# A change to a kernel

A Trainium2 kernel in Tile for eight cores. Each change is traced through the code before it is run; then its result is given, and at the end why.

## The inputs

From the reference program:

~~~python
D_MODEL = 1024
BATCH = 1
SEQ = 256
DEPTH = 1
D_RNN = 1024
RG_BLOCKS = 4
RG_BW = D_RNN // RG_BLOCKS
CONV_W = 4
RG_C = 8.0
N_HEADS = 16
N_KV = 4
HEAD_DIM = 64
HPG = N_HEADS // N_KV
CMP_LEN = 32
CMP_STRIDE = 16
CMP_HID = 256
SEL_LEN = 64
SEL_TOPN = 16
WINDOW = 512
Q_BLK = 64
D_FF = -(-8 * D_MODEL // (3 * 256)) * 256
EPS = 1e-6
FORCE_SCORE = 1e6
Q_W = N_HEADS * HEAD_DIM
KV_W = N_KV * HEAD_DIM
IN_SPLITS = (D_RNN, D_RNN, Q_W, KV_W, KV_W, KV_W, KV_W, KV_W, KV_W, 3 * N_HEADS, 2 * D_MODEL)
D_IN = sum(IN_SPLITS)
kernel_name = "hawk_nsa_parallel_gated_hybrid"
_drawn_inputs = setup_float32
def setup_float32(seed: int = 0) -> dict:
    key = jax.random.key(0)
    ks = jax.random.split(key, 32)
    f32 = jnp.float32
    L = DEPTH
    def nrm(k, shape, fan_in):
        return jax.random.normal(k, shape, f32) * (fan_in ** -0.5)
    a0 = jax.random.uniform(ks[8], (L, D_RNN), f32, 0.9, 0.999)
    return {
        "x": jax.random.normal(ks[0], (BATCH, SEQ, D_MODEL), f32),
        "norm1": 1.0 + 0.02 * jax.random.normal(ks[1], (L, D_MODEL), f32),
        "w_in": nrm(ks[2], (L, D_MODEL, D_IN), D_MODEL),
        "conv_w": nrm(ks[3], (L, CONV_W, D_RNN), CONV_W),
        "conv_b": 0.01 * jax.random.normal(ks[4], (L, D_RNN), f32),
        "rg_wa": nrm(ks[5], (L, RG_BLOCKS, RG_BW, RG_BW), RG_BW),
        "rg_ba": 0.01 * jax.random.normal(ks[6], (L, D_RNN), f32),
        "rg_wi": nrm(ks[7], (L, RG_BLOCKS, RG_BW, RG_BW), RG_BW),
        "rg_bi": 0.01 * jax.random.normal(ks[9], (L, D_RNN), f32),
        "rg_lambda": jnp.log(a0) - jnp.log1p(-a0),
        "q_norm": 1.0 + 0.02 * jax.random.normal(ks[10], (L, HEAD_DIM), f32),
        "k_norm": 1.0 + 0.02 * jax.random.normal(ks[11], (L, 3, HEAD_DIM), f32),
        "cmp_pos_k": 0.02 * jax.random.normal(ks[12], (L, CMP_LEN, HEAD_DIM), f32),
        "cmp_pos_v": 0.02 * jax.random.normal(ks[13], (L, CMP_LEN, HEAD_DIM), f32),
        "cmp_k_w1": nrm(ks[14], (L, CMP_LEN * HEAD_DIM, CMP_HID), CMP_LEN * HEAD_DIM),
        "cmp_k_w2": nrm(ks[15], (L, CMP_HID, HEAD_DIM), CMP_HID),
        "cmp_v_w1": nrm(ks[16], (L, CMP_LEN * HEAD_DIM, CMP_HID), CMP_LEN * HEAD_DIM),
        "cmp_v_w2": nrm(ks[17], (L, CMP_HID, HEAD_DIM), CMP_HID),
        "w_rg_out": nrm(ks[18], (L, D_RNN, D_MODEL), D_RNN),
        "w_nsa_out": nrm(ks[19], (L, Q_W, D_MODEL), Q_W),
        "w_o": nrm(ks[20], (L, D_MODEL, D_MODEL), D_MODEL),
        "norm2": 1.0 + 0.02 * jax.random.normal(ks[21], (L, D_MODEL), f32),
        "w_gate": nrm(ks[22], (L, D_MODEL, D_FF), D_MODEL),
        "w_up": nrm(ks[23], (L, D_MODEL, D_FF), D_MODEL),
        "w_down": nrm(ks[24], (L, D_FF, D_MODEL), D_FF),
    }
def setup_float32(seed=0):
    import zlib
    import numpy as np
    out = dict(_drawn_inputs(seed))
    spreads = {}
    factors = {'norm1': 6.776,
     'conv_b': 7.174,
     'rg_ba': 38.505,
     'rg_bi': 34.521,
     'q_norm': 8.0,
     'k_norm': 8.0,
     'cmp_pos_k': 41.208,
     'cmp_pos_v': 64.0,
     'norm2': 13.037}
    for name, (base, spread) in spreads.items():
        noise = np.random.default_rng([zlib.crc32(name.encode()), seed]).standard_normal(out[name].shape)
        drawn = base * np.exp(spread * noise) if base else spread * noise
        out[name] = __import__('jax').numpy.asarray(drawn.astype(out[name].dtype))
    for name, factor in factors.items():
        out[name] = (out[name] * factor).astype(out[name].dtype)
    return out
def setup_inputs():
    return {k: jnp.asarray(v).astype(jnp.bfloat16) for k, v in setup_float32(0).items()}
~~~

## The kernel

This version passes the check below. Parts that the changes do not touch are left out, as marked.

~~~python
import contextlib
import concourse.bass as bass
from concourse import mybir
from concourse.masks import make_identity
F32 = mybir.dt.float32
BF = mybir.dt.bfloat16
ALU = mybir.AluOpType
ACTF = mybir.ActivationFunctionType
AX = mybir.AxisListType
C8 = ("core_a", "core_b", "hbm")
C4 = ("core_a", "core_b")
GROUPS = [list(range(8))]
def input_shard_spec():
    return {
        "conv_w": (None, None, C4),
        "conv_b": (None, C4),
        "rg_wa": (None, C4, None, "hbm"),
        "rg_wi": (None, C4, None, "hbm"),
        "rg_ba": (None, C8),
        "rg_bi": (None, C8),
        "rg_lambda": (None, C8),
        "w_rg_out": (None, C8, None),
        "w_nsa_out": (None, C8, None),
# ... lines 24 to 27 left out
def kernel(tc, ins, outs):
    nc = tc.nc
    V, S, G, T, SP = nc.vector, nc.scalar, nc.gpsimd, nc.tensor, nc.sync
    x, w_in, out = ins["x"], ins["w_in"][0], outs[0]
    with (
        tc.sbuf_pool(name="cst", bufs=1) as cst,
        tc.sbuf_pool(name="wts", bufs=1) as wts,
        tc.sbuf_pool(name="act", bufs=1) as act,
        tc.sbuf_pool(name="tmp", bufs=2) as tmp,
# ... lines 37 to 39 left out
        tc.psum_pool(name="pc", bufs=1) as pool_c,
        contextlib.ExitStack() as stack,
    ):
        def ps(shape, dt=F32, name="p", tag="a"):
            pool = {"a": pool_a, "s": pool_s, "r": pool_r, "c": pool_c}[tag]
            return pool.tile(shape, dt, name=name, tag=tag)
        order = contextlib.ExitStack()
# ... lines 47 to 53 stand in the diff
        S.dma_start(out=xin[:, 1], in_=x[0, 128:256])
        S.dma_start(out=prow1[:], in_=ins["norm1"][0].rearrange("(k p) -> k p", p=128))
        S.dma_start(out=lamc[:], in_=ins["rg_lambda"][0].rearrange("(p o) -> p o", o=1))
        sp_pid = SP.snap(SP.partition_id())
        sp_grp = SP.snap(sp_pid // 2)
        ident = cst.tile([128, 128], BF, name="ident")
# ... lines 60 to 66 stand in the diff
        V.memset(wz[:], 0.0)
        def preload(func, after, name):
            d = cst.tile([128, 1], F32, name=name)
            S.activation(out=d[:], in_=after, func=func, scale=0.0, bias=1.0)
        def warm(n, tag="r"):
            p = ps([128, 512], name="pwarm", tag=tag)
# ... lines 73 to 87 stand in the diff
        w_nat = wts.tile([128, 8, 304], BF, name="w_nat")
        w_rx = wts.tile([128, 8, 256], BF, name="w_rx")
        w_ry = wts.tile([128, 8, 128], BF, name="w_ry")
# ... lines 91 to 120 stand in the diff
        w_o = wts.tile([128, 8, 1024], BF, name="w_o")
        SP.dma_start(out=w_o[:, 0:4], in_=ins["w_o"][0, 0:512].rearrange("(k p) n -> p k n", p=128))
        SP.dma_start(out=w_o[:, 4:8], in_=ins["w_o"][0, 512:1024].rearrange("(k p) n -> p k n", p=128))
        w_g = wts.tile([128, 8, 352], BF, name="w_g")
        SP.dma_start(out=w_g[:], in_=ins["w_gate"][0].rearrange("(k p) n -> p k n", p=128))
        w_u = wts.tile([128, 8, 352], BF, name="w_u")
        SP.dma_start(out=w_u[:], in_=ins["w_up"][0].rearrange("(k p) n -> p k n", p=128))
        w_d = wts.tile([128, 3, 1024], BF, name="w_d")
        SP.dma_start(out=w_d[:, 0:2, :], in_=ins["w_down"][0, 0:256].rearrange("(k p) n -> p k n", p=128))
        SP.dma_start(out=w_d[0:96, 2, :], in_=ins["w_down"][0, 256:352])
        mhalf = cst.tile([128, 8], F32, name="mhalf")
        V.memset(mhalf[:], -0.5)
        qz = act.tile([128, 4, 256], BF, name="qz")
        V.memset(qz[:], 0.0)
        perm = cst.tile([128, 128], BF, name="perm")
        V.tensor_copy(perm[:, 0:64], ident[:, 64:128])
        V.tensor_copy(perm[:, 64:128], ident[:, 0:64])
        bones = cst.tile([128, 2], BF, name="bones")
        V.memset(bones[:], 0.0)
        V.memset(bones[0:64, 0:1], 1.0)
        V.memset(bones[64:128, 1:2], 1.0)
        mask = cst.tile([128, 128], BF, name="mask")
# ... lines 143 to 149 stand in the diff
        S.activation(out=sq[:], in_=xin[:, 0, :], func=ACTF.Square, accum_out=ssx[:, 0:1])
        pTs = [ps([128, 2, 256], BF, name="pT", tag=t) for t in "sssr"]
        def x_trans(i):
            for k in range(8):
                T.transpose(pTs[k // 2][:, k % 2, i * 128:(i + 1) * 128], xin[:, i, k * 128:(k + 1) * 128], ident[:])
        def pT(k):
            return pTs[k // 2][:, k % 2, :]
# ... lines 157 to 168 stand in the diff
        eqk = act.tile([128, 2], F32, name="eqk")
        V.tensor_scalar(out=eqk[:], in0=ssx[:], scalar1=1e-6, scalar2=None, op0=ALU.mult)
        hT = act.tile([128, 8, 256], BF, name="hT")
        hL = act.tile([128, 8, 256], BF, name="hL")
        def projT(w, name, lo=False, tag="a"):
            p = ps([128, 256], name=name, tag=tag)
            for k in range(8):
                T.matmul(p[:], lhsT=w(k), rhs=hT[:, k, :], start=(k == 0), stop=(k == 7 and not lo))
            if lo:
# ... lines 178 to 205 stand in the diff
        ident2 = cst.tile([128, 32], BF, name="ident2")
        g2h = cst.tile([128, 8], F32, name="g2h")
        cm01 = cst.tile([128, 2, 2, 15], F32, name="cm01")
        cmb = cst.tile([128, 2, 2, 15], F32, name="cmb")
# ... lines 210 to 245 stand in the diff
            pqs = ps([128, 256], name="pqs")
            T.matmul(pqs[:], lhsT=perm[:], rhs=qz[:, 0, :], start=True, stop=False)
            T.matmul(pqs[:], lhsT=perm[:], rhs=qz[:, 3, :], start=False, stop=True)
            V.tensor_copy(qz[64:128, 1, :], pqs[64:128, :])
            S.copy(qz[0:64, 2, :], pqs[0:64, :])
        def q_rms():
            prq = ps([128, 4], name="prq")
            for i in range(2):
                T.matmul(prq[:, 2 * i:2 * i + 2], lhsT=qsq[:, i * 128:(i + 1) * 128], rhs=bones[:], start=True, stop=True)
            for i in range(2):
                V.tensor_scalar(out=rq0[:, 2 * i:2 * i + 2], in0=prq[:, 2 * i:2 * i + 2], scalar1=1.0 / 64,
                                scalar2=eqk[:, i:i + 1], op0=ALU.mult, op1=ALU.add)
        kT = act.tile([128, 256], BF, name="kT")
        vN = act.tile([128, 2, 128], BF, name="vN")
        gth = act.tile([128, 2, 48], F32, name="gth")
        ssk = act.tile([128, 4], F32, name="ssk")
        rk = act.tile([128, 4], F32, name="rk")
        gt = act.tile([128, 2, 3, 2], F32, name="gt")
        pns = []
        def nat(i):
            p = ps([128, 304], name="pnat", tag="s")
            for k in range(8):
                T.matmul(p[:], lhsT=hT[:, k, i * 128:(i + 1) * 128], rhs=w_nat[:, k, :], start=(k == 0), stop=False)
            for k in range(8):
                T.matmul(p[:, 0:128], lhsT=hL[:, k, i * 128:(i + 1) * 128], rhs=w_nat[:, k, 0:128], start=False, stop=(k == 7))
# ... lines 271 to 289 stand in the diff
            pk = ps([128, 256], BF, name="pk", tag="s")
            for i in range(2):
                T.transpose(pk[:, i * 128:(i + 1) * 128], kns[i][:], ident[:])
            V.tensor_scalar(out=kT[:], in0=pk[:], scalar1=gk[:, 0:1], scalar2=None, op0=ALU.mult)
        def gates():
            for i in range(2):
                V.tensor_scalar(out=gt[:, i], in0=gth[:, i, :].rearrange("p (b h) -> p b h", b=3)[:, :, bass.ds(v_pid * 2, 2)],
                                scalar1=0.5, scalar2=0.5, op0=ALU.mult, op1=ALU.add)
# ... lines 298 to 306 left out
        def scores():
            s0 = ps([128, 4, 128], name="s0", tag="s")
            sps.append(s0)
            for c in range(4):
                T.matmul(s0[:, c, :], lhsT=qz[:, c, 0:128], rhs=kT[:, 0:128], start=True, stop=False)
                T.matmul(s0[:, c, :], lhsT=ident[:], rhs=mask[:], start=False, stop=True)
            for h in range(2):
                s = ps([128, 2, 256], name="s1", tag="s")
                sps.append(s)
                for a in range(2):
                    T.matmul(s[:, a, :], lhsT=qz[:, 2 * h + a, 128:256], rhs=kT[:], start=True, stop=False)
                    T.matmul(s[:, a, 128:256], lhsT=ident[:], rhs=mask[:], start=False, stop=True)
        def smax(i, h):
            V.reduce_max(out=mx[:, i, 2 * h:2 * h + (4 if i == 0 else 2)], in_=sps[i + h][:], axis=AX.X)
            for g in ((0, 1) if i == 0 else (h,)):
                V.tensor_scalar(out=nb[:, i, 2 * g:2 * g + 2], in0=mx[:, i, 2 * g:2 * g + 2], scalar1=rq[:, i, g:g + 1],
                                scalar2=-1.0, op0=ALU.mult, op1=ALU.mult)
        def sexp(i, h):
            for a in range(2):
                c = 2 * h + a
                src = sps[0][:, c, :] if i == 0 else sps[1 + h][:, a, :]
                dst = P0[:, c, :] if i == 0 else P1[:, c, :]
                S.activation(out=dst, in_=src, func=ACTF.Exp, scale=rq[:, i, h:h + 1], bias=nb[:, i, c:c + 1],
                             accum_out=sums[:, i, c:c + 1])
# ... lines 331 to 339 left out
        def ptrans(i, h):
            if i == 0:
                pt0 = ps([128, 4, 128], BF, name="pt0", tag="s")
                for c in range(4):
                    T.transpose(pt0[:, c, :], P0[:, c, :], ident[:])
                V.tensor_copy(PT0[:], pt0[:])
            else:
                pt1 = ps([128, 2, 2, 128], BF, name="pt1", tag="s")
                for a in range(2):
                    for b in range(2):
                        T.transpose(pt1[:, a, b, :], P1[:, 2 * h + a, b * 128:(b + 1) * 128], ident[:])
                V.tensor_copy(PT1[:, 2 * h:2 * h + 2], pt1[:])
        xr = act.tile([128, 2, 256], BF, name="xr")
# ... lines 353 to 358 left out
        hs = act.tile([128, 256], F32, name="hs")
        zy = act.tile([128, 256], F32, name="zy")
        y2 = act.tile([128, 256], F32, name="y2")
# ... lines 362 to 386 stand in the diff
                                   in1=xr[:, bass.ds(v_half, 1), :].rearrange("p o t -> p (o t)"), op0=ALU.add, op1=ALU.mult)
        def rg_sqrt():
            S.activation(out=m2[:], in_=m2[:], func=ACTF.Sqrt)
            preload(ACTF.Exp, m2[:, 1:2], "dm2")
        def rg_scan():
            V.memset(m2[:, 0:1], 1.0)
            V.tensor_tensor(out=u[:], in0=u[:], in1=m2[:], op=ALU.mult)
            V.tensor_tensor_scan(out=hs[:], data0=av[:], data1=u[:], initial=0.0, op0=ALU.mult, op1=ALU.add)
        SQC = 0.044715 ** 0.5
        GC = 0.7978845608028654
        def rg_y():
            p = projT(lambda k: w_ry[:, k, :], "pry", tag="r")
            V.tensor_tensor(out=zy[:], in0=p[:], in1=Rb[:], op=ALU.mult)
            S.activation(out=y2[:], in_=zy[:], func=ACTF.Square, scale=SQC)
            V.scalar_tensor_tensor(out=y2[:], in0=y2[:], scalar=1.0, in1=zy[:], op0=ALU.add, op1=ALU.mult)
        def rg_y2():
            S.activation(out=y2[:], in_=y2[:], func=ACTF.Tanh, scale=GC)
            V.scalar_tensor_tensor(out=zy[:], in0=y2[:], scalar=1.0, in1=zy[:], op0=ALU.add, op1=ALU.mult)
        def rg_u():
            V.scalar_tensor_tensor(out=ua[:], in0=zy[:], scalar=0.25, in1=hs[:], op0=ALU.mult, op1=ALU.mult)
        def out_proj(w, act_in, dst, tags):
            for n2 in range(4):
                p = ps([128, 2, 256], name="po", tag=tags[n2])
                for n in range(2):
                    T.matmul(p[:, n, :], lhsT=w[:, (2 * n2 + n) * 128:(2 * n2 + n + 1) * 128], rhs=act_in, start=True, stop=True)
                if n2 % 2 == 0:
                    V.tensor_copy(dst[:, 2 * n2:2 * n2 + 2, :], p[:])
                else:
                    S.copy(dst[:, 2 * n2:2 * n2 + 2, :], p[:])
        ya = act.tile([128, 8, 256], BF, name="ya")
# ... lines 417 to 423 stand in the diff
        sc = cb[:, 256:316].rearrange("p (a b c) -> p a b c", a=2, b=2)
        hidx = act.tile([128, 2, 2, 15], F32, name="hidx")
        hid2 = act.tile([128, 2, 2, 15], F32, name="hid2")
# ... lines 427 to 433 left out
        def strided(ap, hf):
            a0 = ap[:, hf:hf + 1]
            return bass.AP(a0.tensor, a0.offset, [list(a0.ap[0]), [2, 16], [16, 15]])
        cps = []
        def cmp_z(m):
            p = projT(lambda k: w_kv[:, k, m:m + 2].rearrange("p a b -> p (a b)"), "pkc")
            cps.append(p)
        def cmp_blk(m):
            for hf in range(2):
                p = cps[(m + hf) % 2]
                r = slice(64 * hf, 64 * hf + 64)
                V.tensor_tensor(out=blk[r, m, :, 0:15], in0=strided(p[r, :], hf), in1=strided(Rb[r, :], hf), op=ALU.mult)
        def cmp_hid(m):
            for c in range(2):
                for j in range(16):
                    T.matmul(hidps[:, m, c, :], lhsT=w_c1[:, m, j, c * 128:(c + 1) * 128], rhs=blk[:, m, j, :],
                             start=(j == 0), stop=(j == 15))
        def cmp_gelu(m):
            hx, h2_ = hidx[:, m], hid2[:, m]
            V.tensor_copy(hx, hidps[:, m, :, 15:16].to_broadcast([128, 2, 15]))
            V.tensor_tensor(out=hx, in0=hidps[:, m, :, 0:15], in1=hx, op=ALU.add)
            S.activation(out=h2_, in_=hx, func=ACTF.Square, scale=SQC)
        def cmp_gelu2(m):
            hx, h2_ = hidx[:, m], hid2[:, m]
            V.scalar_tensor_tensor(out=h2_, in0=h2_, scalar=1.0, in1=hx, op0=ALU.add, op1=ALU.mult)
            S.activation(out=h2_, in_=h2_, func=ACTF.Tanh, scale=GC)
            V.scalar_tensor_tensor(out=hidb[:, m], in0=h2_, scalar=1.0, in1=hx, op0=ALU.add, op1=ALU.mult)
        def cmp_w2(m):
            for c in range(2):
                T.matmul(pc2[0:15, m, :], lhsT=hidb[:, m, c, :], rhs=w_c2[:, m, c, :], start=(c == 0), stop=(c == 1))
            if m == 1:
                V.tensor_scalar(out=vc[0:15, :], in0=pc2[0:15, 1, :], scalar1=0.5, scalar2=None, op0=ALU.mult)
# ... lines 466 to 470 left out
        def cmp_s():
            T.matmul(pkt, lhsT=kcn[0:15, :], rhs=ident[0:15, 0:15], start=True, stop=True)
            V.tensor_scalar(out=kcT[0:64, :], in0=pkt, scalar1=gk[0:64, 1:2], scalar2=None, op0=ALU.mult)
            for i in range(2):
                for h in range(2):
                    T.matmul(sc[:, i, h, :], lhsT=qz[:, 2 * h, i * 128:(i + 1) * 128], rhs=kcT[:], start=True, stop=True)
        def b15(ap):
            return ap.unsqueeze(2).to_broadcast([128, 4, 15])
        def cmp_sm():
            V.tensor_tensor(out=e4[:], in0=sc.rearrange("p a b c -> p (a b) c"), in1=b15(rq[:].rearrange("p a b -> p (a b)")), op=ALU.mult)
            V.tensor_tensor(out=e4[:], in0=e4[:], in1=cmb[:].rearrange("p a b c -> p (a b) c"), op=ALU.add)
            V.reduce_max(out=st4[:], in_=e4[:], axis=AX.X)
            V.tensor_tensor(out=e4[:], in0=e4[:], in1=b15(st4[:]), op=ALU.subtract)
            S.activation(out=e4[:], in_=e4[:], func=ACTF.Exp)
        def cmp_sm2():
            V.tensor_tensor(out=e4[:], in0=e4[:], in1=cm01[:].rearrange("p a b c -> p (a b) c"), op=ALU.mult)
            V.reduce_sum(out=st5[:], in_=e4[:], axis=AX.X)
            V.tensor_scalar(out=st5[:], in0=st5[:], scalar1=1e-30, scalar2=None, op0=ALU.max)
            V.reciprocal(st5[:], st5[:])
            V.tensor_tensor(out=st5[:].rearrange("p (i h) -> p i h", i=2), in0=st5[:].rearrange("p (i h) -> p i h", i=2),
                            in1=gt[:, :, 0, :], op=ALU.mult)
            V.tensor_tensor(out=pcn[:, :, 0:15], in0=e4[:], in1=b15(st5[:]), op=ALU.mult)
        def cmp_pt():
            pct = ps([16, 4, 128], name="pct")
            for c in range(4):
                T.matmul(pct[:, c, :], lhsT=pcn[:, c, :], rhs=ident[:], start=True, stop=True)
            V.tensor_copy(pcT[0:16], pct[:])
        oT = act.tile([128, 256], BF, name="oT")
        ovs = []
        def pv_main():
            po = ps([128, 2, 128], name="pov")
            ovs.append(po)
# ... lines 503 to 512 left out
            V.tensor_copy(oT[:], po[:].rearrange("p a b -> p (a b)"))
# ... lines 514 to 516 left out
        def mg(m):
            p = projT(lambda k: w_mg[:, k, m, :], "pmg")
            V.tensor_tensor(out=mgz[:, m, :], in0=p[:], in1=Rb[:], op=ALU.mult)
            S.activation(out=mgt[:, m, :], in_=mgz[:, m, :], func=ACTF.Tanh, scale=0.5)
# ... lines 521 to 525 left out
        dsts = [ya_r, mg_r, yb_r, h2r, Rn, x1c, *yd_r, *fr]
        cc = stack.enter_context(tc.collective(replica_groups=GROUPS, shared_outs=[d[:] for d in dsts], sems=len(dsts)))
        def xchg(dst, src, **pat):
# ... lines 529 to 562 stand in the diff
        G.memset(pcn[:], 0.0)
        G.memset(cm01[:], 1.0)
        for i in range(2):
            for h in range(2):
                G.affine_select(out=cm01[:, i, h, :], in_=cm01[:, i, h, :], compare_op=ALU.is_ge, fill=0.0,
                                base=128 * i - 31, pattern=[[-16, 15]], channel_multiplier=1)
        G.tensor_scalar(out=cmb[:], in0=cm01[:], scalar1=-1.0, scalar2=1e30, op0=ALU.add, op1=ALU.mult)
        G.tensor_scalar(out=ident2[:], in0=ident[:, 0:32], scalar1=2.0, scalar2=None, op0=ALU.mult)
        smax(0, 0)
        order.close()
        sexp(0, 0)
# ... lines 574 to 623 stand in the diff
        T.transpose(ppg[:], prow2[:], ident[0:8, 0:8])
        V.tensor_scalar(out=g2h[:], in0=ppg[:], scalar1=0.5, scalar2=None, op0=ALU.mult)
        order.enter_context(tc.manual_schedule(engines={mybir.EngineType.PE}))
        def sum8(src, tag):
            p = ps([128, 256], name="psum8", tag=tag)
            for r in range(8):
                T.matmul(p[:], lhsT=ident[:], rhs=src[:, r].rearrange("p a b -> p (a b)"), start=(r == 0), stop=(r == 7))
            return p
        preload(ACTF.Sqrt, yb[:, 7, 255:256], "dm3")
        t1 = act.tile([128, 8, 32], F32, name="t1")
        t2 = act.tile([128, 8, 32], F32, name="t2")
        tT = act.tile([128, 8, 32], BF, name="tT")
        p = sum8(ya_r, "a")
# ... lines 637 to 651 stand in the diff
        x1q = act.tile([128, 8, 32], BF, name="x1q")
        S.activation(out=x1q[:], in_=px1[:], func=ACTF.Square, scale=0.5)
        pn2 = ps([128, 32], name="pn2", tag="a")
        for k in range(8):
            T.matmul(pn2[:], lhsT=ones[:], rhs=x1q[:, k, :], start=(k == 0), stop=(k == 7))
        warm(8)
        r2 = act.tile([128, 2, 32], F32, name="r2")
        V.tensor_scalar(out=r2[:, 0, :], in0=pn2[:], scalar1=1.0 / 1024, scalar2=1e-6, op0=ALU.mult, op1=ALU.add)
        S.activation(out=r2[:, 0, :], in_=r2[:, 0, :], func=ACTF.Sqrt)
        preload(ACTF.Silu, r2[:, 0, 0:1], "dm4")
# ... lines 662 to 664 left out
        V.tensor_scalar(out=x1b[:], in0=px1[:], scalar1=0.5, scalar2=None, op0=ALU.mult)
        xchg(x1c, x1b[:], rearrange="R p S t -> S p R t")
        ff = act.tile([128, 3, 256], BF, name="ff")
        Rf = Rn[:].rearrange("p a b -> p (a b)")
        for f in range(3):
            m = 128 if f < 2 else 96
            pg = ps([128, 256], name="pgt", tag="a")
            pu = ps([128, 256], name="put", tag="r")
            for w, pp in ((w_g, pg), (w_u, pu)):
                for k in range(8):
                    T.matmul(pp[0:m, :], lhsT=w[:, k, f * 128:f * 128 + m], rhs=h2r[:, k].rearrange("p a b -> p (a b)"),
                             start=(k == 0), stop=(k == 7))
            sg = tmp.tile([128, 256], F32, name="sg")
# ... lines 678 to 700 stand in the diff
                     start=True, stop=False)
            for r in range(8):
                T.matmul(pf[:], lhsT=ident[:], rhs=yd_r[i][:, r, :], start=False, stop=(r == 7))
            V.tensor_copy(fo[i][:], pf[:])
            xchg(fr[i], fo[i][:], repeat="R p c -> S p R c")
            (SP if i == 0 else S).dma_start(out=out[0, i * 128:(i + 1) * 128, :], in_=fr[i][:].rearrange("p a b -> p (a b)"))
        order.close()
~~~

## The check

Each version is built for the chip and then run in the instruction-level simulator with its race detector on. The run must end, and the outputs must be finite and agree with the reference within bounds. A version can fail by a data race, a semaphore race, a deadlock, NaN or inf, wrong values, a read of memory that it has not written, or a refusal by the build. The simulator fills memory that was never written with NaN and refuses most reads of bytes that still belong to an earlier tile. Tile gives a tile its slot at its first write; tiles of one tag take their slots in the order in which the code first writes them, while other ready work may be reordered; a deadlock over slots is found when the kernel is built.

## Change 1, to the kernel above

~~~diff
--- before.py
+++ after.py
@@ -47,7 +47,8 @@
         order.enter_context(tc.manual_schedule())
         xin = act.tile([128, 2, 1024], BF, name="xin")
         prow1 = cst.tile([8, 128], BF, name="prow1")
-        prow = cst.tile([64, 128], BF, name="prow")
+        prowA = cst.tile([12, 128], BF, name="prowA")
+        prowB = cst.tile([36, 128], BF, name="prowB")
         prow2 = cst.tile([8, 128], BF, name="prow2")
         lamc = cst.tile([128, 1], BF, name="lamc")
         SP.dma_start(out=xin[:, 0], in_=x[0, 0:128])
@@ -60,7 +61,7 @@
         make_identity(nc, ident[:])
         one1 = cst.tile([128, 2], F32, name="one1")
         V.memset(one1[:], 1.0)
-        V.memset(prow[:], 0.0)
+        V.memset(prowB[:], 0.0)
         ones = cst.tile([128, 128], BF, name="ones")
         V.memset(ones[:], 1.0)
         wz = cst.tile([128, 512], BF, name="wz")
@@ -73,15 +74,12 @@
             for _ in range(n):
                 T.matmul(p[:], lhsT=ones[:], rhs=wz[:], start=True, stop=True)
         preload(ACTF.Softplus, one1[:, 0:1], "dm0")
-        for dst, src in ((prow[29:30, 0:64], ins["q_norm"][:, :]), (prow[29:30, 64:128], ins["q_norm"][:, :]),
-                         (prow[30:31, :], ins["k_norm"][0, 1:3].rearrange("(o a) d -> o (a d)", o=1)),
-                         (prow[31:32, 0:64], ins["k_norm"][:, 0]),
-                         (prow[32:48, :], ins["cmp_pos_k"][0].rearrange("(j l) d -> j (l d)", l=2)),
-                         (prow[48:64, :], ins["cmp_pos_v"][0].rearrange("(j l) d -> j (l d)", l=2)),
-                         (prow[16:24, :], ins["conv_w"][0].rearrange("w (h p) -> (w h) p", p=128)),
-                         (prow[24:26, :], ins["conv_b"][0].rearrange("(h p) -> h p", p=128)),
-                         (prow[26:27, :], ins["rg_ba"][:, :]), (prow[27:28, :], ins["rg_bi"][:, :]),
-                         (prow2[:], ins["norm2"][0].rearrange("(k p) -> k p", p=128))):
+        for dst, src in ((prowA[0:8, :], ins["conv_w"][0].rearrange("w (h p) -> (w h) p", p=128)),
+                         (prowA[8:10, :], ins["conv_b"][0].rearrange("(h p) -> h p", p=128)),
+                         (prowA[10:11, :], ins["rg_ba"][:, :]), (prowA[11:12, :], ins["rg_bi"][:, :]),
+                         (prowB[0:1, 0:64], ins["q_norm"][:, :]), (prowB[0:1, 64:128], ins["q_norm"][:, :]),
+                         (prowB[1:2, :], ins["k_norm"][0, 1:3].rearrange("(o a) d -> o (a d)", o=1)),
+                         (prowB[2:3, 0:64], ins["k_norm"][:, 0])):
             G.dma_start(out=dst, in_=src)
         wi = w_in.rearrange("(k p) n -> p k n", p=128)
         w_q = wts.tile([128, 8, 128], BF, name="w_q")
@@ -91,30 +89,30 @@
         w_kv = wts.tile([128, 8, 3, 64], BF, name="w_kv")
         w_mg = wts.tile([128, 8, 2, 128], BF, name="w_mg")
         KV0 = 3072
+        w_c1 = wts.tile([128, 2, 16, 256], BF, name="w_c1")
+        w_c2 = wts.tile([128, 2, 2, 64], BF, name="w_c2")
+        w_a = wts.tile([128, 2, 2, 128], BF, name="w_a")
+        w_ro = wts.tile([128, 1024], BF, name="w_ro")
+        w_no = wts.tile([128, 1024], BF, name="w_no")
         SP.dma_start(out=w_q[:], in_=wi[:, :, bass.ds(sp_pid * 128 + 2048, 128)])
+        SP.dma_start(out=w_rx[:], in_=wi[:, :, bass.ds(sp_grp * 256, 256)])
+        SP.dma_start(out=w_a[:, 0], in_=ins["rg_wa"][0, 0].rearrange("(k p) n -> p k n", p=128))
+        SP.dma_start(out=w_a[:, 1], in_=ins["rg_wi"][0, 0].rearrange("(k p) n -> p k n", p=128))
         for dst, src in ((0, 2), (1, 4), (2, 3), (3, 5)):
             SP.dma_start(out=w_nat[:, :, dst * 64:(dst + 1) * 64],
                          in_=wi[:, :, bass.ds(sp_grp * 64 + (KV0 + src * 256), 64)])
         SP.dma_start(out=w_nat[:, :, 256:304], in_=wi[:, :, 4608:4656])
         for m in range(2):
             SP.dma_start(out=w_kv[:, :, m, :], in_=wi[:, :, bass.ds(sp_grp * 64 + (KV0 + m * 256), 64)])
-        w_c1 = wts.tile([128, 2, 16, 256], BF, name="w_c1")
-        w_c2 = wts.tile([128, 2, 2, 64], BF, name="w_c2")
-        w_a = wts.tile([128, 2, 2, 128], BF, name="w_a")
         SP.dma_start(out=w_c1[:, 0], in_=ins["cmp_k_w1"][0].rearrange("(j p) h -> p j h", p=128))
         SP.dma_start(out=w_c2[:, 0], in_=ins["cmp_k_w2"][0].rearrange("(j p) h -> p j h", p=128))
-        SP.dma_start(out=w_rx[:], in_=wi[:, :, bass.ds(sp_grp * 256, 256)])
-        SP.dma_start(out=w_a[:, 0], in_=ins["rg_wa"][0, 0].rearrange("(k p) n -> p k n", p=128))
-        SP.dma_start(out=w_a[:, 1], in_=ins["rg_wi"][0, 0].rearrange("(k p) n -> p k n", p=128))
+        SP.dma_start(out=w_ry[:], in_=wi[:, :, bass.ds(sp_pid * 128 + 1024, 128)])
         SP.dma_start(out=w_c1[:, 1], in_=ins["cmp_v_w1"][0].rearrange("(j p) h -> p j h", p=128))
         SP.dma_start(out=w_c2[:, 1], in_=ins["cmp_v_w2"][0].rearrange("(j p) h -> p j h", p=128))
-        SP.dma_start(out=w_ry[:], in_=wi[:, :, bass.ds(sp_pid * 128 + 1024, 128)])
-        w_ro = wts.tile([128, 1024], BF, name="w_ro")
         SP.dma_start(out=w_ro[:], in_=ins["w_rg_out"][0])
+        SP.dma_start(out=w_no[:], in_=ins["w_nsa_out"][0])
         for m in range(2):
             SP.dma_start(out=w_mg[:, :, m, :], in_=wi[:, :, bass.ds(sp_pid * 128 + (4656 + 1024 * m), 128)])
-        w_no = wts.tile([128, 1024], BF, name="w_no")
-        SP.dma_start(out=w_no[:], in_=ins["w_nsa_out"][0])
         xown = act.tile([128, 1024], BF, name="xown")
         V.memset(xown[:], 0.0)
         SP.dma_start(out=xown[0:32, :], in_=x[0, bass.ds(sp_pid * 32, 32), :])
@@ -143,7 +141,10 @@
         V.memset(mask[:], 0.0)
         v_pid = V.snap(V.partition_id())
         v_half = V.snap(v_pid % 2)
-        warm(6)
+        zx = act.tile([128, 2, 260], BF, name="zx")
+        V.memset(zx[:, :, 0:3], 0.0)
+        cb = ps([128, 512], name="cb", tag="c")
+        warm(4)
         par1 = cst.tile([128, 8], F32, name="par1")
         ssx = act.tile([128, 2], F32, name="ssx")
         sq = tmp.tile([128, 1024], BF, name="sq")
@@ -157,12 +158,11 @@
         x_trans(0)
         pps1 = ps([128, 8], BF, name="pps1")
         T.transpose(pps1[:], prow1[:], ident[0:8, 0:8])
-        V.tensor_copy(par1[:], pps1[:])
         x_trans(1)
-        warm(2)
         sq = tmp.tile([128, 1024], BF, name="sq")
         V.tensor_tensor_reduce(out=sq[:], in0=xin[:, 1, :], in1=xin[:, 1, :], scale=1.0, scalar=0.0,
                                op0=ALU.mult, op1=ALU.add, accum_out=ssx[:, 1:2])
+        V.tensor_copy(par1[:], pps1[:])
         V.tensor_scalar(out=ssx[:], in0=ssx[:], scalar1=1.0 / 1024, scalar2=1e-6, op0=ALU.mult, op1=ALU.add)
         rsx = act.tile([128, 2], F32, name="rsx")
         G.tensor_tensor(out=rsx[:], in0=ssx[:], in1=mhalf[:, 0:2], op=ALU.pow)
@@ -178,28 +178,23 @@
                 for k in range(8):
                     T.matmul(p[:], lhsT=w(k), rhs=hL[:, k, :], start=False, stop=(k == 7))
             return p
-        for k in range(8):
-            S.activation(out=hT[:, k, :], in_=pT(k), func=ACTF.Copy, scale=par1[:, k:k + 1])
-        for k in range(8):
-            V.scalar_tensor_tensor(out=hL[:, k, :], in0=pT(k), scalar=par1[:, k:k + 1], in1=hT[:, k, :],
-                                   op0=ALU.mult, op1=ALU.subtract)
         sp = cst.tile([128, 1], F32, name="sp")
         S.activation(out=sp[:], in_=lamc[:], func=ACTF.Softplus, scale=-1.0)
+        pq = ps([128, 256], name="pq")
+        for a in range(4):
+            S.activation(out=hT[:, a, :], in_=pT(a), func=ACTF.Copy, scale=par1[:, a:a + 1])
+            V.tensor_scalar(out=hT[:, a + 4, :], in0=pT(a + 4), scalar1=par1[:, a + 4:a + 5], scalar2=None, op0=ALU.mult)
+            for k in (a, a + 4):
+                T.matmul(pq[:], lhsT=w_q[:, k, :], rhs=hT[:, k, :], start=(k == 0), stop=False)
         preload(ACTF.Exp, sp[:], "dm1")
-        pq = ps([128, 256], name="pq")
-        pw = ps([128, 256], name="pw")
-        for k in range(10):
-            if k < 8:
-                T.matmul(pq[:], lhsT=w_q[:, k, :], rhs=hT[:, k, :], start=(k == 0), stop=False)
-            if k >= 2:
-                T.matmul(pq[:], lhsT=w_q[:, k - 2, :], rhs=hL[:, k - 2, :], start=False, stop=(k == 9))
-            if k < 8:
-                T.matmul(pw[:], lhsT=ones[:], rhs=wz[:, 0:256], start=True, stop=True)
         sp4 = cst.tile([128, 2], F32, name="sp4")
         hrs = act.tile([128, 2], F32, name="hrs")
+        rsh = act.tile([128, 2], BF, name="rsh")
+        rsl = act.tile([128, 2], F32, name="rsl")
         dg = act.tile([128, 2, 2, 128], BF, name="dg")
         Rb = act.tile([128, 256], F32, name="Rb")
-        par = cst.tile([128, 64], F32, name="par")
+        parA = cst.tile([128, 12], F32, name="parA")
+        parB = cst.tile([128, 36], F32, name="parB")
         gk = cst.tile([128, 2], F32, name="gk")
         hb = cst.tile([128, 2], F32, name="hb")
         cdiag = cst.tile([128, 8, 128], BF, name="cdiag")
@@ -210,36 +205,37 @@
         kcT = act.tile([128, 15], BF, name="kcT")
         vc = act.tile([128, 64], BF, name="vc")
         pcT = act.tile([128, 4, 128], BF, name="pcT")
-        zx = act.tile([128, 2, 260], BF, name="zx")
         pcn = act.tile([128, 4, 16], BF, name="pcn")
         blk = act.tile([128, 2, 16, 16], BF, name="blk")
         G.affine_select(out=mask[:], in_=mask[:], compare_op=ALU.is_ge, fill=-1e30, base=0,
                         pattern=[[-1, 128]], channel_multiplier=1)
-        def params_pe():
-            pps = ps([128, 64], BF, name="pps", tag="r")
-            T.transpose(pps[:], prow[:], ident[0:64, 0:64])
-            S.copy(par[:], pps[:])
-        def params():
+        pA, pB, pR = cb[:, 208:220], cb[:, 220:256], cb[:, 256:512]
+        def params_a():
+            T.matmul(pA, lhsT=prowA[:], rhs=ident[0:12, 0:12], start=True, stop=True)
+            V.tensor_copy(parA[:], pA)
             V.tensor_scalar(out=sp4[:, 0:1], in0=sp[:], scalar1=4.0, scalar2=None, op0=ALU.mult)
             V.tensor_scalar(out=sp4[:, 1:2], in0=sp[:], scalar1=-4.0, scalar2=None, op0=ALU.mult)
-            V.tensor_scalar(out=gk[:, 0:1], in0=par[:, 29:30], scalar1=par[:, 30:31], scalar2=0.125, op0=ALU.mult, op1=ALU.mult)
-            V.tensor_scalar(out=gk[:, 1:2], in0=par[:, 29:30], scalar1=par[:, 31:32], scalar2=0.125, op0=ALU.mult, op1=ALU.mult)
-            V.tensor_scalar(out=hb[:], in0=par[:, 26:28], scalar1=0.5, scalar2=None, op0=ALU.mult)
+            V.tensor_scalar(out=hb[:], in0=parA[:, 10:12], scalar1=0.5, scalar2=None, op0=ALU.mult)
+        def params_b():
+            T.matmul(pB, lhsT=prowB[:], rhs=ident[0:36, 0:36], start=True, stop=True)
+            V.tensor_copy(parB[:], pB)
+            V.tensor_scalar(out=gk[:, 0:1], in0=parB[:, 0:1], scalar1=parB[:, 1:2], scalar2=0.125, op0=ALU.mult, op1=ALU.mult)
+            V.tensor_scalar(out=gk[:, 1:2], in0=parB[:, 0:1], scalar1=parB[:, 2:3], scalar2=0.125, op0=ALU.mult, op1=ALU.mult)
         def diag_r():
             for i in range(2):
-                V.tensor_scalar(out=dg[:, 0, i, :], in0=ident[:], scalar1=rsx[:, i:i + 1], scalar2=None, op0=ALU.mult)
-                V.scalar_tensor_tensor(out=dg[:, 1, i, :], in0=ident[:], scalar=rsx[:, i:i + 1], in1=dg[:, 0, i, :],
-                                       op0=ALU.mult, op1=ALU.subtract)
+                G.tensor_scalar(out=dg[:, 0, i, :], in0=ident[:], scalar1=rsx[:, i:i + 1], scalar2=None, op0=ALU.mult)
+            G.tensor_copy(rsh[:], rsx[:])
+            G.tensor_tensor(out=rsl[:], in0=rsx[:], in1=rsh[:], op=ALU.subtract)
+            for i in range(2):
+                G.tensor_scalar(out=dg[:, 1, i, :], in0=ident[:], scalar1=rsl[:, i:i + 1], scalar2=None, op0=ALU.mult)
         def bcast_r():
-            pR = ps([128, 256], name="pR", tag="r")
             for l in range(2):
-                T.matmul(pR[:], lhsT=ones[:], rhs=dg[:, l].rearrange("p a b -> p (a b)"), start=(l == 0), stop=(l == 1))
-            S.copy(Rb[:], pR[:])
+                T.matmul(pR, lhsT=ones[:], rhs=dg[:, l].rearrange("p a b -> p (a b)"), start=(l == 0), stop=(l == 1))
+            S.copy(Rb[:], pR)
         qsq = act.tile([128, 256], BF, name="qsq")
         def q_ev():
             V.tensor_copy(qz[0:64, 0, :], pq[0:64, :])
             V.tensor_copy(qz[64:128, 3, :], pq[64:128, :])
-            S.activation(out=qsq[:], in_=pq[:], func=ACTF.Square)
         rq = act.tile([128, 2, 2], F32, name="rq")
         rq0 = act.tile([128, 4], F32, name="rq0")
         def q_swap():
@@ -271,19 +267,24 @@
             pns.append(p)
         def nat_ev(i):
             p = pns[i]
+            kk = tmp.tile([128, 128], F32, name="kk")
+            V.tensor_copy(kk[:], p[:, 0:128])
             for a in range(2):
                 sk = tmp.tile([128, 64], BF, name="sk")
-                S.activation(out=sk[:], in_=p[:, a * 64:(a + 1) * 64], func=ACTF.Square,
-                             accum_out=ssk[:, 2 * i + a:2 * i + a + 1])
-            S.activation(out=gth[:, i, :], in_=p[:, 256:304], func=ACTF.Tanh, scale=hrs[:, i:i + 1])
+                V.tensor_tensor_reduce(out=sk[:], in0=kk[:, a * 64:(a + 1) * 64], in1=kk[:, a * 64:(a + 1) * 64], scale=1.0, scalar=0.0,
+                                       op0=ALU.mult, op1=ALU.add, accum_out=ssk[:, 2 * i + a:2 * i + a + 1])
+            kks.append(kk)
             V.tensor_scalar(out=ssk[:, 2 * i:2 * i + 2], in0=ssk[:, 2 * i:2 * i + 2], scalar1=1.0 / 64,
                             scalar2=eqk[:, i:i + 1], op0=ALU.mult, op1=ALU.add)
             V.tensor_scalar(out=vN[:, i, :], in0=p[:, 128:256], scalar1=rsx[:, i:i + 1], scalar2=None, op0=ALU.mult)
+        def nat_g(i):
+            S.activation(out=gth[:, i, :], in_=pns[i][:, 256:304], func=ACTF.Tanh, scale=hrs[:, i:i + 1])
+        kks = []
         kns = []
         def k_norm(i):
             kn = tmp.tile([128, 128], BF, name="kn")
             for a in range(2):
-                V.tensor_scalar(out=kn[:, a * 64:(a + 1) * 64], in0=pns[i][:, a * 64:(a + 1) * 64],
+                V.tensor_scalar(out=kn[:, a * 64:(a + 1) * 64], in0=kks[i][:, a * 64:(a + 1) * 64],
                                 scalar1=rk[:, 2 * i + a:2 * i + a + 1], scalar2=None, op0=ALU.mult)
             kns.append(kn)
         def k_trans():
@@ -362,25 +363,27 @@
         ua = act.tile([128, 256], BF, name="ua")
         rxs = []
         def rg_x(hf):
-            p = projT(lambda k: w_rx[:, k, hf * 128:(hf + 1) * 128], "prx", tag="r")
+            p = projT(lambda k: w_rx[:, k, hf * 128:(hf + 1) * 128], "prx", tag="ar"[hf])
             rxs.append(p)
         def rg_zx(hf):
             p = rxs[hf]
             V.tensor_tensor(out=zx[:, hf, 3:259], in0=p[:], in1=Rb[:], op=ALU.mult)
         def rg_conv(hf):
-            pc = ps([128, 256], name="pc", tag="r")
+            pc = ps([128, 256], name="pc", tag="ra"[hf])
             for j in range(4):
                 T.matmul(pc[:], lhsT=cdiag[:, 2 * j + hf, :], rhs=zx[:, hf, j:j + 256], start=(j == 0), stop=(j == 3))
-            V.tensor_scalar(out=xr[:, hf, :], in0=pc[:], scalar1=par[:, 24 + hf:25 + hf], scalar2=None, op0=ALU.add)
+            V.tensor_scalar(out=xr[:, hf, :], in0=pc[:], scalar1=parA[:, 8 + hf:9 + hf], scalar2=None, op0=ALU.add)
         def rg_gate(m):
             p = ps([128, 256], name="pg", tag="r")
             for k in range(2):
                 T.matmul(p[:], lhsT=w_a[:, m, k, :], rhs=xr[:, k, :], start=(k == 0), stop=(k == 1))
             S.activation(out=thg[:, m, :], in_=p[:], func=ACTF.Tanh, scale=0.5, bias=hb[:, m:m + 1])
-        def rg_a():
+        def rg_a1():
             S.activation(out=av[:], in_=thg[:, 0, :], func=ACTF.Exp, scale=sp4[:, 1:2], bias=sp4[:, 1:2])
             S.activation(out=tl[:], in_=thg[:, 0, :], func=ACTF.Tanh, scale=sp4[:, 0:1], bias=sp4[:, 0:1])
+        def rg_a2():
             V.tensor_tensor(out=a2[:], in0=av[:], in1=av[:], op=ALU.mult)
+        def rg_a3():
             V.scalar_tensor_tensor(out=m2[:], in0=a2[:], scalar=1.0, in1=tl[:], op0=ALU.add, op1=ALU.mult)
         def rg_ui():
             V.scalar_tensor_tensor(out=u[:], in0=thg[:, 1, :], scalar=1.0,
@@ -417,7 +420,6 @@
         ya_r = act.tile([128, 8, 8, 32], BF, name="ya_r")
         yb = act.tile([128, 8, 256], BF, name="yb")
         yb_r = act.tile([128, 8, 8, 32], BF, name="yb_r")
-        cb = ps([128, 512], name="cb", tag="c")
         hidps = cb[:, 0:64].rearrange("p (m c n) -> p m c n", m=2, c=2)
         pc2 = cb[:, 64:192].rearrange("p (m d) -> p m d", m=2)
         pkt = cb[0:64, 192:207]
@@ -529,34 +531,58 @@
             sem = cc.sems[[d is dst for d in dsts].index(True)]
             inc = cc.remote_dma_broadcast_einops(dst[:], src, remote_sem=sem, **pat)
             cc.wait_inc(sem, inc, acquire=[dst[:]])
+        rg_x(0)
+        params_a()
+        rg_x(1)
+        diag_r()
+        bcast_r()
+        for r in (0, 2, 4, 6, 1, 3, 5, 7):
+            S.activation(out=cdiag[:, r, :], in_=ident[:], func=ACTF.Copy, scale=parA[:, r:r + 1])
+        for dst, src in ((prowB[4:20, :], ins["cmp_pos_k"][0].rearrange("(j l) d -> j (l d)", l=2)),
+                         (prowB[20:36, :], ins["cmp_pos_v"][0].rearrange("(j l) d -> j (l d)", l=2)),
+                         (prow2[:], ins["norm2"][0].rearrange("(k p) -> k p", p=128))):
+            G.dma_start(out=dst, in_=src)
+        for k in range(8):
+            if k == 7:
+                rg_zx(0)
+                rg_zx(1)
+                rg_conv(0)
+                rg_conv(1)
+            V.scalar_tensor_tensor(out=hL[:, k, :], in0=pT(k), scalar=par1[:, k:k + 1], in1=hT[:, k, :],
+                                   op0=ALU.mult, op1=ALU.subtract)
+            T.matmul(pq[:], lhsT=w_q[:, k, :], rhs=hL[:, k, :], start=False, stop=(k == 7))
+        S.activation(out=qsq[:], in_=pq[:], func=ACTF.Square)
+        rg_gate(0)
+        rg_gate(1)
+        rg_a1()
+        q_ev()
         nat(0)
-        q_ev()
+        V.tensor_scalar(out=hrs[:], in0=rsx[:], scalar1=0.5, scalar2=None, op0=ALU.mult)
+        rg_ui()
         q_swap()
         q_rms()
-        V.tensor_scalar(out=hrs[:], in0=rsx[:], scalar1=0.5, scalar2=None, op0=ALU.mult)
+        rg_a2()
+        nat_ev(0)
+        rg_a3()
         nat(1)
-        nat_ev(0)
-        diag_r()
         G.tensor_copy(w_kv[:, :, 2, :], w_kv[:, :, 0, :])
-        G.tensor_tensor(out=rq[:].rearrange("p a b -> p (a b)"), in0=rq0[:], in1=mhalf[:, 0:4], op=ALU.pow)
         G.tensor_tensor(out=rk[:, 0:2], in0=ssk[:, 0:2], in1=mhalf[:, 0:2], op=ALU.pow)
+        rg_sqrt()
         nat_ev(1)
         G.tensor_tensor(out=rk[:, 2:4], in0=ssk[:, 2:4], in1=mhalf[:, 0:2], op=ALU.pow)
-        params_pe()
-        bcast_r()
+        G.tensor_tensor(out=rq[:].rearrange("p a b -> p (a b)"), in0=rq0[:], in1=mhalf[:, 0:4], op=ALU.pow)
+        nat_g(0)
+        nat_g(1)
+        params_b()
+        cmp_z(0)
         k_norm(0)
-        cmp_z(0)
-        params()
         k_norm(1)
         cmp_z(1)
-        G.memset(zx[:], 0.0)
         for m in range(2):
-            G.tensor_copy(blk[:, m, :, 15], par[:, 32 + 16 * m:48 + 16 * m])
+            G.tensor_copy(blk[:, m, :, 15], parB[:, 4 + 16 * m:20 + 16 * m])
         k_trans()
         cmp_blk(0)
         scores()
-        for r in (0, 2, 4, 6, 1, 3, 5, 7):
-            S.activation(out=cdiag[:, r, :], in_=ident[:], func=ACTF.Copy, scale=par[:, 16 + r:17 + r])
         G.memset(kcT[:], 0.0)
         G.memset(vc[:], 0.0)
         G.memset(pcT[:], 0.0)
@@ -574,50 +600,39 @@
         cmp_hid(0)
         smax(1, 0)
         sexp(0, 1)
+        cmp_gelu(0)
+        cmp_gelu2(0)
         smax(1, 1)
-        cmp_blk(1)
-        cmp_gelu(0)
-        rg_x(0)
+        rg_scan()
         sexp(1, 0)
-        rg_zx(0)
-        cmp_gelu2(0)
-        rg_x(1)
         cmp_w2(0)
         cmp_kn()
-        rg_zx(1)
-        rg_conv(0)
-        rg_conv(1)
+        cmp_blk(1)
         sexp(1, 1)
         gates()
+        cmp_s()
+        cmp_sm()
+        cmp_sm2()
+        rg_y()
+        rg_y2()
+        rg_u()
         pscale(0, 0)
         ptrans(0, 0)
-        cmp_s()
-        rg_gate(0)
-        rg_gate(1)
-        cmp_sm()
         pscale(1, 0)
         ptrans(1, 0)
-        rg_a()
-        cmp_sm2()
         pscale(1, 1)
         ptrans(1, 1)
-        rg_ui()
-        rg_sqrt()
         cmp_hid(1)
         cmp_gelu(1)
+        cmp_gelu2(1)
+        cmp_w2(1)
         cmp_pt()
-        rg_y()
-        rg_scan()
-        cmp_gelu2(1)
-        rg_y2()
-        cmp_w2(1)
-        rg_u()
         out_proj(w_ro, ua[:], ya, "rara")
         xchg(ya_r, ya[:].rearrange("p n (s t) -> p n s t", s=8), rearrange="R p n S t -> S p R n t")
         pv_main()
+        out_proj(w_no, oT[:], yb, "rsrs")
         mg(0)
         mg(1)
-        out_proj(w_no, oT[:], yb, "rsrs")
         xchg(mg_r, mgt[:].rearrange("p m (s t) -> p m s t", s=8), rearrange="R p m S t -> S p R m t")
         xchg(yb_r, yb[:].rearrange("p n (s t) -> p n s t", s=8), rearrange="R p n S t -> S p R n t")
         ppg = ps([128, 8], BF, name="ppg")
@@ -637,15 +652,17 @@
         V.scalar_tensor_tensor(out=t1[:], in0=mg_r[:, :, 0, :], scalar=1.0, in1=p[:].rearrange("p (a b) -> p a b", a=8),
                                op0=ALU.add, op1=ALU.mult)
         px1 = ps([128, 8, 32], name="px1", tag="s")
-        warm(8)
+        warm(5)
         p = sum8(yb_r, "a")
         V.scalar_tensor_tensor(out=t2[:], in0=mg_r[:, :, 1, :], scalar=1.0, in1=p[:].rearrange("p (a b) -> p a b", a=8),
                                op0=ALU.add, op1=ALU.mult)
         V.tensor_tensor(out=tT[:], in0=t1[:], in1=t2[:], op=ALU.add)
+        warm(3)
         for n in range(8):
             T.matmul(px1[:, n, :], lhsT=xown[:, n * 128:(n + 1) * 128], rhs=ident2[:], start=True, stop=False)
             for k in range(8):
                 T.matmul(px1[:, n, :], lhsT=w_o[:, k, n * 128:(n + 1) * 128], rhs=tT[:, k, :], start=False, stop=(k == 7))
+        warm(4)
         h2 = act.tile([128, 8, 32], BF, name="h2")
         V.tensor_tensor(out=h2[:], in0=px1[:], in1=g2h[:].unsqueeze(2).to_broadcast([128, 8, 32]), op=ALU.mult)
         xchg(h2r, h2[:], repeat="R p k t -> S p k R t")
@@ -678,23 +695,25 @@
             su = tmp.tile([128, 256], F32, name="su")
             V.tensor_tensor(out=sg[0:m, :], in0=pg[0:m, :], in1=Rf[0:m, :], op=ALU.mult)
             S.activation(out=sg[0:m, :], in_=sg[0:m, :], func=ACTF.Silu)
-            V.tensor_tensor(out=su[0:m, :], in0=pu[0:m, :], in1=Rf[0:m, :], op=ALU.mult)
-            V.tensor_tensor(out=ff[0:m, f, :], in0=sg[0:m, :], in1=su[0:m, :], op=ALU.mult)
+            V.tensor_tensor(out=su[0:m, :], in0=sg[0:m, :], in1=Rf[0:m, :], op=ALU.mult)
+            V.tensor_tensor(out=ff[0:m, f, :], in0=su[0:m, :], in1=pu[0:m, :], op=ALU.mult)
         yd = [act.tile([128, 1024], BF, name=f"yd{i}") for i in range(2)]
         fo = [act.tile([128, 128], BF, name=f"fo{i}") for i in range(2)]
+        pdn = [[ps([128, 512], name="pdn", tag=t) for t in tt] for tt in ("ss", "sc")]
+        def down(i, n, fs):
+            for f in fs:
+                m = 128 if f < 2 else 96
+                T.matmul(pdn[i][n][:], lhsT=ff[0:m, f, i * 128:(i + 1) * 128], rhs=w_d[0:m, f, n * 512:(n + 1) * 512],
+                         start=(f == 0), stop=(f == 2))
+        down(0, 0, (0, 1))
+        down(0, 1, (0, 1))
         for i in range(2):
-            for n in range(2):
-                p = ps([128, 512], name="pdn", tag="s")
-                for f in range(3):
-                    m = 128 if f < 2 else 96
-                    T.matmul(p[:], lhsT=ff[0:m, f, i * 128:(i + 1) * 128], rhs=w_d[0:m, f, n * 512:(n + 1) * 512],
-                             start=(f == 0), stop=(f == 2))
-                if n == 0:
-                    V.tensor_copy(yd[i][:, 0:512], p[:])
-                else:
-                    S.copy(yd[i][:, 512:1024], p[:])
+            down(i, 0, (2,) if i == 0 else (0, 1, 2))
+            down(i, 1, (2,) if i == 0 else (0, 1, 2))
+            V.tensor_copy(yd[i][:, 0:512], pdn[i][0][:])
+            S.copy(yd[i][:, 512:1024], pdn[i][1][:])
             xchg(yd_r[i], yd[i][:].rearrange("p (s c) -> p s c", s=8), rearrange="R p S c -> S p R c")
-        warm(6)
+        warm(3)
         for i in range(2):
             pf = ps([128, 128], name="pf", tag="a")
             T.matmul(pf[:], lhsT=x1c[:].rearrange("p a b -> p (a b)")[:, i * 128:(i + 1) * 128], rhs=ident[:],
~~~

### Trace

1. Hunks in order.
 - `prow` (64 rows) becomes `prowA` (12) and `prowB` (36); the memset moves to `prowB`.
 - Parameter DMAs are re-indexed; the `cmp_pos_*` and `prow2` loads move later.
 - SP weight loads are reordered.
 - The `zx` memset goes to V for columns 0:3; `cb` (tag c) is declared early; `warm` counts change.
 - The `par1` copy moves after the V reduction.
 - `hT` is split between S and V and interleaved with `pq` matmuls; `pw` goes. The `hL` loop moves down.
 - `params`, `diag_r` and `bcast_r` use `cb` columns 208:220, 220:256, 256:512; `dg` is built on G.
 - `nat_ev` copies keys to `kk`; `nat_g` is split out.
 - `rg_x` and `rg_conv` take tags "ar" and "ra"; `rg_a` is split in three.
 - The main call order is rewritten.
 - The tail moves `warm`, the Rf product and the `pdn` tiles (tags s, s, s, c).

2. Rows and columns. `conv_w` per core is 4 by 256, so `w (h p)` gives rows 0..7; `conv_b` gives 8, 9; the biases 10, 11. All 12 rows of `prowA` are written, so the missing memset leaves nothing unwritten. `cdiag` index r = 2j+hf reads `parA[:, r]`; the conv bias reads 8+hf; `hb` reads 10:12. In `prowB`, row 0 is q_norm in both halves, row 1 k_norm 1 and 2, row 2 k_norm 0 in its first half with zeros behind, rows 4..19 and 20..35 the positions. `parB[:, 4+16m:20+16m]` gives 4..19 and 20..35. Row 3 is zero from the memset and unused. The indices agree.

3. The new transposes are matmuls: lhsT `prowA` is K=12, M=128, rhs `ident[0:12, 0:12]`, output [128,12] fp32; `prowB` likewise with 36. Identity times bf16 in fp32 is exact.

4. Does sharing `cb` break an accumulation? The Trainium skill's PSUM page says a `first_mm` clears bits over the whole bank by quadrant, so an open group there would be lost. In `cb` the multi-matmul groups are `pR` (l=0, 1), `hidps` (16 each) and `pc2` (2 each). Each is issued back to back under `tc.manual_schedule()`; `pA`, `pB`, `pkt` and `sc` are single matmuls. No group is split by another's start.

 Overlap: `pR` 256:512 covers `sc` 256:316. `S.copy(Rb[:], pR)` is traced before `cmp_s`, and the dependency on the same tile orders it. `pA` 208:220 does not meet `pkt` 192:207. Engines sharing the bank are serialised by Tile's tracking.

5. Slots. Eight banks with c=1. The old code held `pTs` "sss" together and held `pq` beside `pw`, so at least s=3, a=2; likely r=2, and then the sum is 8.

 Tag r: the first `pwarm` ends; `pTs[3]` holds one slot; `prx` of `rg_x(1)` takes the other. At k=7, before `hL[7]` reads `pT(7)`, `rg_conv(0)` asks for r. Does it wait on `pTs[3]`, whose last reader is later on V? V has just issued `rg_zx(0)` and `rg_zx(1)`, and `rg_zx(1)` is the only reader of the second `prx`. That slot is freed, and slots come from a free pool, not a fixed rotation. `pc` takes it.

 Tag a: `pps1` is freed by the `par1` copy; `pq` holds the other slot; the `prx` of `rg_x(0)` takes the freed one; after `rg_zx(0)`, `rg_conv(1)` takes it again. `pq` stays open until `q_ev`. Under fixed rotation both requests would cycle; with the free pool neither does.

6. The k=7 cycle across engines: V `rg_zx` needs `Rb` from S; S needs `pR` from PE; PE needs `dg` from G; G needs `rsx`, computed long before. `rg_conv` needs `cdiag`, eight S activations queued before the loop and needing `ident` and `parA`. V then waits on PE for `pc`, whose inputs are all issued, and continues to `hL[7]`. No back edge.

7. `pq`: a=0 first does k=0 with start, then k=4, and so on to k=7, then the eight `hL` terms, stop at k=7. Other matmuls between go to other banks, so its bits survive. `qsq` and `q_ev` read afterwards. The sum is the same sixteen terms.

8. `hT` on V: `pT(a + 4)` is PSUM bf16, scalar `par1` is SBUF, output SBUF; legal. S reads `pTs[a//2]`, V `pTs[2+a//2]`: different banks.

9. `zx`: memset covers 0:3, `rg_zx` writes 3:259, conv reads at most 3+256=259 exclusive. Column 259 is never read.

10. `diag_r` on G: all operands are SBUF, which GpSimd needs since it cannot reach PSUM. `dg[0]` is bf16(rsx) on the diagonal, `rsh` the same rounding, `rsl` the remainder, `dg[1]` its bf16. The pair equals the old split. Each core stays in its own partitions.

11. `nat_ev`: `kk` has two slots for two calls, both held until `k_norm(1)`; no third is written. The reduction reads SBUF fp32 and accumulates in fp32 `ssk`. `pns` is held to `nat_g`, before `k_trans`: two `pnat` plus `pk` fit s=3, and the score tiles come after `pk` is read and the others freed.

12. Ordering. `hrs` is written before `nat_g`. `sp4` and `hb` come from `params_a`, before the gates. `rg_a1`, `rg_a2`, `rg_a3`, `rg_sqrt`, `rg_scan` run in that order with `rg_ui` before the scan. `gates()` precedes `cmp_sm2`, which reads `gt`. `params_b` precedes `blk` column 15 and `gk` use. The two `pkc` tiles hold both a slots until `cmp_blk(1)`; until then only s and `cb` are asked for, and the next a request is `pct`. `cmp_w2(1)` and `cmp_pt` precede `pv_main`. `pscale`, `cmp_kn` and part of `pv_main` are left out.

13. Tail: `silu(pg*Rf)*Rf*pu` equals the old product, with one PSUM input per V instruction. `pdn` takes three s slots after `px1` has its readers, and c after the last `cb` reader. `down(0, n, (0, 1))` starts at f=0 and stops at f=2 in its own bank. All four tiles live at once fit. The extra `warm` tiles use r and are read by nobody.

14. Space: `kk` adds 1 KiB per partition, the rest small; `pw` only leaves PSUM. The total cannot be formed.

15. Weighing: no fault found. The riskiest access is the r slot taken by `rg_conv(0)` at k=7 while `pTs[3]` is alive; `rg_zx(1)` just before it frees the other slot. The remaining doubt is slot handling. The forecast is a pass.

Verdict before the run: it passes the check (chance of passing: 84 in 100).

### Result

The version passed the check.

## Why change 1 passed

A near version was refused by the build:

~~~text
ValueError: I-379: Engine Pool is invalid for TensorScalarPtr instruction. Must be DVE. A scalar_tensor_tensor runs only on the Vector engine (DVE), and the compiler refuses the program. Use nc.vector.scalar_tensor_tensor
~~~

From that version to this one:

~~~diff
--- before.py
+++ after.py
@@ -190,4 +190,6 @@
         sp4 = cst.tile([128, 2], F32, name="sp4")
         hrs = act.tile([128, 2], F32, name="hrs")
+        rsh = act.tile([128, 2], BF, name="rsh")
+        rsl = act.tile([128, 2], F32, name="rsl")
         dg = act.tile([128, 2, 2, 128], BF, name="dg")
         Rb = act.tile([128, 256], F32, name="Rb")
@@ -223,7 +225,8 @@
             for i in range(2):
                 G.tensor_scalar(out=dg[:, 0, i, :], in0=ident[:], scalar1=rsx[:, i:i + 1], scalar2=None, op0=ALU.mult)
+            G.tensor_copy(rsh[:], rsx[:])
+            G.tensor_tensor(out=rsl[:], in0=rsx[:], in1=rsh[:], op=ALU.subtract)
             for i in range(2):
-                G.scalar_tensor_tensor(out=dg[:, 1, i, :], in0=ident[:], scalar=rsx[:, i:i + 1], in1=dg[:, 0, i, :],
-                                       op0=ALU.mult, op1=ALU.subtract)
+                G.tensor_scalar(out=dg[:, 1, i, :], in0=ident[:], scalar1=rsl[:, i:i + 1], scalar2=None, op0=ALU.mult)
         def bcast_r():
             for l in range(2):
@@ -361,5 +364,5 @@
         rxs = []
         def rg_x(hf):
-            p = projT(lambda k: w_rx[:, k, hf * 128:(hf + 1) * 128], "prx", tag="r")
+            p = projT(lambda k: w_rx[:, k, hf * 128:(hf + 1) * 128], "prx", tag="ar"[hf])
             rxs.append(p)
         def rg_zx(hf):
@@ -367,5 +370,5 @@
             V.tensor_tensor(out=zx[:, hf, 3:259], in0=p[:], in1=Rb[:], op=ALU.mult)
         def rg_conv(hf):
-            pc = ps([128, 256], name="pc", tag="r")
+            pc = ps([128, 256], name="pc", tag="ra"[hf])
             for j in range(4):
                 T.matmul(pc[:], lhsT=cdiag[:, 2 * j + hf, :], rhs=zx[:, hf, j:j + 256], start=(j == 0), stop=(j == 3))
~~~

The most fragile place is the new `diag_r`, moved from V to G. The refused version wrote the low part with `G.scalar_tensor_tensor`, and the message states the rule: that instruction runs only on the Vector engine. This version splits it into operations that the build accepted on G: `G.tensor_copy(rsh[:], rsx[:])` rounds to bf16, `G.tensor_tensor(out=rsl[:], in0=rsx[:], in1=rsh[:], op=ALU.subtract)` takes the remainder, and `G.tensor_scalar(out=dg[:, 1, i, :], in0=ident[:], scalar1=rsl[:, i:i + 1]` spreads it over the diagonal. `dg[:, 0]` rounds the same `rsx`, so the two levels still add up to `rsx` except for the bf16 rounding of the low part. All operands lie in SBUF, which the PSUM page requires of GpSimd.

The same diff moves `rg_x` to `tag="ar"[hf]` and `rg_conv` to `tag="ra"[hf]`. With both on tag r, `pTs[3]` would still await `hL[7]` while two `prx` tiles are asked for; if r has two slots (the pool line is left out), the second `prx` needs a release that comes only later. The build stopped at the instruction check, so that second effect was not run.

On a chip. No chip run of this version is shown, and a pass in the simulator leaves that open.

The trace in hindsight. The forecast was right, and step 10 found the G operands in SBUF and the split equivalent, but never asked which instructions G accepts, the very point on which the near version failed. Step 5's sizes a=2, s=3, r=2 rest on left-out pool lines and a sum to eight banks; its "slots come from a free pool" is how Tile allots slots, and the pass settles that doubt. Step 12's "until then only s and `cb` are asked for" holds in the printed code: `rg_y` asks for r, but after `cmp_blk(1)`. Step 4 is false where it has each group issued "under `tc.manual_schedule()`": `order.close()` stands before the calls of `cmp_hid` and `cmp_w2`, so for `hidps` and `pc2` the manual schedule does not fix the order. Two slips are harmless: step 1 gives `diag_r` columns of `cb`, though it writes only SBUF tiles, and step 11 holds both `kk` tiles until `k_norm(1)`, though the first is last read in `k_norm(0)`. Step 14 gives no space total; the pass settles it.

To carry over. When elementwise work moves from the Vector engine to GpSimd, check each instruction kind against what that engine accepts, besides where its operands lie; here `scalar_tensor_tensor` was refused while `tensor_scalar`, `tensor_tensor` and `tensor_copy` were built.
